# A change to a kernel

A Trainium2 kernel in raw Bass. Each change is traced through the code before it is run; then its result is given, and at the end why.

## The inputs

From the reference program:

~~~python
D_MODEL = 2048
BATCH = 1
SEQ = 256
DEPTH = 1
N_META = 16
EPS = 1e-6
HG_HEADS = 8
HG_KDIM = 128
HG_VDIM = 128
HG_WIDTH_K = HG_HEADS * HG_KDIM
HG_WIDTH_V = HG_HEADS * HG_VDIM
HG_CHUNK = 64
AT_HEADS = 8
AT_HDIM = 128
AT_WIDTH = AT_HEADS * AT_HDIM
IDX_HEADS = 16
IDX_HDIM = 64
IDX_TOPK_MAX = 256
Q_BLOCK = 128
D_FF = 5632
CONV_W = 3
IN_SIZES = (HG_WIDTH_K, HG_WIDTH_K, HG_WIDTH_V, HG_WIDTH_V,
            AT_WIDTH, AT_WIDTH, AT_WIDTH,
            IDX_HEADS * IDX_HDIM, IDX_HDIM, IDX_HEADS,
            D_MODEL, D_MODEL)
D_IN = sum(IN_SIZES)
kernel_name = "hgrn2_dsa_gated_hybrid_block"
_drawn_inputs = setup_inputs
def setup_inputs(seed: int = 0) -> dict:
    key = jax.random.key(seed)
    ks = jax.random.split(key, 20)
    nrm = jax.random.normal
    f32 = jnp.float32
    def gain(k, shape):
        return 1.0 + 0.02 * nrm(k, shape, f32)
    return {
        "x": nrm(ks[0], (BATCH, SEQ, D_MODEL), f32),
        "meta_tokens": nrm(ks[1], (N_META, D_MODEL), f32),
        "attn_norm_w": gain(ks[2], (DEPTH, D_MODEL)),
        "w_in": nrm(ks[3], (DEPTH, D_MODEL, D_IN), f32) * D_MODEL ** -0.5,
        "hgrn_lb_logits": 0.5 * nrm(ks[4], (DEPTH + 1, HG_WIDTH_K), f32),
        "hgrn_norm_w": gain(ks[5], (DEPTH, HG_VDIM)),
        "idx_k_norm_w": gain(ks[6], (DEPTH, IDX_HDIM)),
        "w_branch_hgrn": nrm(ks[7], (DEPTH, HG_WIDTH_V, D_MODEL), f32) * HG_WIDTH_V ** -0.5,
        "w_branch_dsa": nrm(ks[8], (DEPTH, AT_WIDTH, D_MODEL), f32) * AT_WIDTH ** -0.5,
        "w_out": nrm(ks[9], (DEPTH, D_MODEL, D_MODEL), f32) * D_MODEL ** -0.5,
        "ffn_norm_w": gain(ks[10], (DEPTH, D_MODEL)),
        "w_ffn_gate": nrm(ks[11], (DEPTH, D_MODEL, D_FF), f32) * D_MODEL ** -0.5,
        "w_ffn_up": nrm(ks[12], (DEPTH, D_MODEL, D_FF), f32) * D_MODEL ** -0.5,
        "ffn_conv_w": nrm(ks[13], (DEPTH, CONV_W, D_FF), f32) * CONV_W ** -0.5,
        "ffn_conv_b": 0.01 * nrm(ks[14], (DEPTH, D_FF), f32),
        "w_ffn_down": nrm(ks[15], (DEPTH, D_FF, D_MODEL), f32) * D_FF ** -0.5,
        "final_norm_w": gain(ks[16], (D_MODEL,)),
    }
def setup_inputs(seed=0):
    import zlib
    import numpy as np
    out = dict(_drawn_inputs(seed))
    spreads = {}
    factors = {'attn_norm_w': 2.87,
     'hgrn_lb_logits': 2.773,
     'hgrn_norm_w': 6.902,
     'idx_k_norm_w': 3.861,
     'ffn_norm_w': 3.937,
     'ffn_conv_b': 28.5,
     'final_norm_w': 8.42}
    for name, (base, spread) in spreads.items():
        noise = np.random.default_rng([zlib.crc32(name.encode()), seed]).standard_normal(out[name].shape)
        drawn = base * np.exp(spread * noise) if base else spread * noise
        out[name] = __import__('jax').numpy.asarray(drawn.astype(out[name].dtype))
    for name, factor in factors.items():
        out[name] = (out[name] * factor).astype(out[name].dtype)
    return out
~~~

## The kernel

This version passes the check below. Parts that the changes do not touch are left out, as marked.

~~~python
from contextlib import ExitStack
import concourse.bass as bass
from concourse import mybir
F32 = mybir.dt.float32
F32R = mybir.dt.float32r
ACT = mybir.ActivationFunctionType
ALU = mybir.AluOpType
AX = mybir.AxisListType
ds = bass.ds
P = 128
D = 2048
KT = D // P
META, SEQ = 16, 256
T = META + SEQ
T0 = META - 2
TQ = T - T0
# ... lines 17 to 19 left out
FH = FT // 2
CH = 16
# ... lines 22 to 35 left out
U_G = U_ATT + 24
U_MERGE = U_G + 8
U_OUT = U_MERGE + 16
# ... lines 39 to 44 left out
V_ATTN, V_FFN, V_LB0, V_LB1, V_HGN, V_IDXK, V_CB = 0, 16, 32, 40, 48, 49, 50
V_A = 94
# ... lines 47 to 53 left out
class Steps:
    def __init__(self, sem):
        self.sem, self.base, self.per, self.i, self.j = sem, 0, 0, None, 0
    def enter(self, i, per):
        self.base, self.i, self.per, self.j = self.base + self.j, i, per, 0
    def leave(self, times):
        assert self.j == self.per, (self.j, self.per)
        self.base, self.i, self.j = self.base + self.per * times, None, 0
    def value(self):
        return self.base + self.j if self.i is None else self.i * self.per + (self.base + self.j)
    def link(self, eng, ins):
        ins.then_inc(self.sem, 1)
        self.j += 1
        eng.wait_ge(self.sem, self.value())
def hybrid_block(nc, x, meta_tokens, attn_norm_w, w_in, hgrn_lb_logits, hgrn_norm_w, idx_k_norm_w,
# ... lines 69 to 71 left out
    with ctx:
# ... lines 73 to 75 left out
        def at(name, offset, shape, dt=F32):
            size = 4
            for n in shape[1:]:
                size *= n
            assert offset + size <= SLAB, (name, offset + size)
            return nc.alloc_sbuf_tensor_at(name, shape, dt, offset=ORIGIN + offset, align_bytes=8)
# ... lines 82 to 84 left out
        w_hi = [at(f"w_hi{i}", 32768 + 8192 * i, [P, KT, P], F32R) for i in range(4)]
        w_lo = [at(f"w_lo{i}", 65536 + 8192 * i, [P, KT, P], F32R) for i in range(4)]
        down_hi, down_lo = ([t[:].rearrange("p (a g) c -> p a (g c)", a=4) for t in w] for w in (w_hi, w_lo))
        UA = 98304
        u_hi = at("u_hi", UA, [P, KT, T], F32R)
        u_lo = at("u_lo", UA + 17408, [P, KT, T], F32R)
        u2_hi = at("u2_hi", UA, [P, KT, TQ], F32R)
        u2_lo = at("u2_lo", UA + 17408, [P, KT, TQ], F32R)
        R = [133120 + ZB * j for j in range(9)]
        m_hi = at("m_hi", R[0], [P, KT, TQ], F32R)
        m_lo = at("m_lo", R[0] + 16512, [P, KT, TQ], F32R)
        BIAS = R[8]
        STG = BIAS + 2304
        CON = STG + 4112
# ... lines 99 to 139 left out
        z_g = at("z_g", R[3], [P, HEADS, TQ])
        o_sq = at("o_sq", R[0], [P, HEADS, TQ])
        o_rs = at("o_rs", R[1], [P, HEADS, TQ])
        yh_hi = at("yh_hi", UA, [P, HEADS, TQ], F32R)
        yh_lo = at("yh_lo", UA + 8704, [P, HEADS, TQ], F32R)
# ... lines 145 to 151 stand in the diff
        g_raw = [at(f"g_raw{a}", BIAS + 1032 * a, [P, TQ]) for a in range(2)]
        hid_hi = at("hid_hi", R[0], [P, FH, SEQ], F32R)
        hid_lo = at("hid_lo", R[0] + FH * SEQ * 4, [P, FH, SEQ], F32R)
        conv = [at(f"conv{a}", R[7] + 5184 + 1024 * a, [P, SEQ]) for a in range(2)]
        h_tok = [at(f"h_tok{c}", HRES + 8256 * c, [P, 2, D // 2]) for c in range(2)]
        fin_row = at("fin_row", UA, [P, D])
# ... lines 158 to 161 left out
        bias = at("bias", BIAS, [P, 2, T])
        bias2 = at("bias2", BIAS + 2176, [2, CH])
        ident = at("ident", CON, [P, P])
        ones = at("ones", CON + 512, [P, P])
        vec_a = at("vec_a", CON + 1152, [P, V_A])
        vec_b = at("vec_b", CON + 1536, [P, V_B])
        vec_c = at("vec_c", CON + 1888, [P, V_C])
        eps = at("eps", CON + 2144, [P, 1])
        spare = at("spare", CON + 2152, [P, 6])
        lb = at("lb", CON + 2176, [P, 4, HEADS])
        rstat = at("rstat", CON + 2304, [P, 8])
        iw_tok = at("iw_tok", CON + 2336, [P, 2, IDXH])
# ... lines 174 to 179 stand in the diff
        hi_half = sem("hi_half")
        lo_half = sem("lo_half")
        hi_ready = sem("hi_ready")
        lo_ready = sem("lo_ready")
        projected = sem("projected")
# ... lines 185 to 187 left out
        out_free = sem("out_free")
        ff_taken = sem("ff_taken")
        down_added = sem("down_added")
# ... lines 191 to 261 left out
        ya_ready = sem("ya_ready")
# ... lines 263 to 268 left out
        yh_hi_ready = sem("yh_hi_ready")
        yh_ready = sem("yh_ready")
        gate_in = [sem(f"gate_in{a}") for a in range(4)]
        gate_sig = sem("gate_sig")
# ... lines 273 to 280 stand in the diff
        u2h_ready = sem("u2h_ready")
        u2l_ready = sem("u2l_ready")
        conv_ready = sem("conv_ready")
        silu_ready = sem("silu_ready")
        hid_ready = sem("hid_ready")
        hidh_ready = sem("hidh_ready")
        hidl_ready = sem("hidl_ready")
# ... lines 288 to 301 left out
        wo_cols = w_out[0].rearrange("(k p) n -> p k n", p=P)
        wg_cols = w_ffn_gate[0].rearrange("(k p) n -> p k n", p=P)
        wu_cols = w_ffn_up[0].rearrange("(k p) n -> p k n", p=P)
        bh_cols = w_branch_hgrn[0].rearrange("(k p) n -> p k n", p=P)
# ... lines 306 to 311 stand in the diff
        landed_by = [16 * sum(loads[p % 2:p + 1:2]) for p in range(N_PANELS)]
        def down_at(j, i):
            q = 4 * (j // 2) + i
            return q // FH, q % FH
        def down_bank(half, chunk, u, t):
            return 4 * ((chunk + half + 1) % 2) + 2 * t + u
        def chunk_cols(c, t, u):
            return h_tok[c][:, t, :].rearrange("p (g u c) -> p u g c", u=2, c=P)[:, u, :, :]
        @block.sync
        def _(sp):
# ... lines 322 to 324 left out
            sp.dma_start(x_tok[0][P - META:P, :], meta_tokens).then_inc(x_in[0], 16)
            for t in range(2):
                sp.dma_start(x_tok[1 + t][:], x_rows[:, t, :]).then_inc(x_in[1 + t], 16)
            sp.dma_start(raw[0][:, :, 0:KEYS], w_cols[:, :, C_IK:C_IK + KEYS]).then_inc(landed[0], 16)
            def load(p, slot, source, guarded=True):
                if guarded:
                    sp.wait_ge(lo_ready, 2 * p - 2)
                sp.dma_start(raw[slot][:], source).then_inc(landed[slot], 16)
# ... lines 333 to 364 left out
            for half, (u_ff, u_down) in enumerate(((U_FF, U_DOWN), (U_FF2, U_DOWN2))):
# ... lines 366 to 369 left out
                for j in range(0, FH, 2):
                    p = (u_down + j) // 2
                    sp.wait_ge(lo_ready, 2 * p - 2)
                    for a, b in ((0, 2), (2, 4)) if p in split else ((0, 4),):
                        c, f = down_at(j, a)
                        rows = slice(half * FH + f, half * FH + f + b - a)
                        sp.dma_start(raw_d[p % 2][:, a:b, :], wd_rows[:, rows, 1024 * c:1024 * c + 1024])\
                          .then_inc(landed[p % 2], 16)
                    if half == 1 and j == 4:
                        sp.wait_ge(projected, u_down)
# ... lines 380 to 388 left out
        def _(pool):
            steps = Steps(pool_step)
# ... lines 391 to 459 left out
            with pool.Fori(1, 8) as h:
                pool.wait_ge(logits, h)
                stage_head(h)
            def gate_pair(n, slot):
                pool.dma_start(gates[slot][:], gate_spill[:, :, :].rearrange("p (g k) t -> p g k t", g=2)
                               [:, :, n, :]).then_inc(gate_in[slot], 16)
            pool.wait_ge(qkv_staged, 3 * HEADS)
            for n in range(4):
                gate_pair(n, n)
            with pool.Fori(1, 4) as i:
                for a in range(4):
                    pool.wait_ge(m_ready, 4 * i + (a - 3))
# ... lines 472 to 480 stand in the diff
                ins = pool.tensor_tensor(h_sq[:], src, src, ALU.mult)
                if last:
                    ins.then_inc(ssq_ready, 1)
                else:
                    steps.link(pool, ins)
# ... lines 486 to 506 stand in the diff
            def products(acc, s, ks, mov_hi, mov_lo, wk=None, first=0, last=KT - 1):
                for k in ks:
                    mm(acc, w_hi[s][:, k, :], mov_hi(k), start=(k == first), stop=False)
                    mm(acc, w_hi[s][:, k, :], mov_lo(k), start=False, stop=False)
                    ins = mm(acc, w_lo[s][:, k, :], mov_hi(k), start=False, stop=(k == last))
                return ins
            def tokens(t0, hi=u_hi, lo=u_lo, end=T):
                return lambda k: hi[:, k, t0:end], lambda k: lo[:, k, t0:end]
            def project(n, s, bank, t0, parts=((0, KT),), between=()):
                pe.wait_ge(lo_ready, n + 1)
                for q, (a, b) in enumerate(parts):
                    ins = products(ps[bank][:, 0:T - t0], s, range(a, b), *tokens(t0))
                    if q == len(parts) - 1:
                        ins.then_inc(projected, 1)
# ... lines 521 to 528 left out
            nc.tensor.transpose(ps[5][:, 0:KT], vec_rows[0:KT, 0, :], ident[0:KT, 0:KT]).then_inc(norm_turned, 1)
            warm_up(18)
            def keys(ks):
                for k in ks:
# ... lines 533 to 537 left out
                    if k == KT - 1:
                        ins.then_inc(projected, 2)
            beside = {7: (0, 2), 8: (2, 3), 9: (3, 4), 10: (4, 5), 11: (5, 6), 12: (6, 7), 13: (7, 8), 14: (8, 9),
                      15: (9, 10)}
            for k in range(KT):
# ... lines 543 to 552 left out
                bank, cols = ps[2 + k % 6], slice(P * k, P * k + P)
# ... lines 554 to 575 left out
            products(ps[0][:, 0:TQ], 2, range(8, KT), *tokens(T0)).then_inc(projected, 1)
# ... lines 577 to 615 left out
            def diagonal(g):
                pe.wait_ge(diag_taken, 2 * g)
                for a in range(2):
                    for j in range(4):
                        cols = slice(META + P * a, META + P * a + P)
# ... lines 621 to 645 left out
            def turn_v(h):
                pe.wait_ge(*((hv_copied, h - 1) if h >= 2 else (meta_taken, 4)))
                bank = ps[6 + h % 2]
# ... lines 649 to 651 left out
            def meta_outputs(g):
# ... lines 653 to 655 left out
                for j in range(4):
                    rows = slice(32 * j, 32 * j + CH)
                    mm(ps[2 + j][:, 0:TQ], v_meta[rows, g, :], intra_meta[rows, g, :], start=True, stop=False,
                       skip_group_check=True)
            def outputs(h):
                pe.wait_ge(hv_copied, h + 1)
                o, part = ps[2 + h % 4], intra[h // 4]
                mm(o[:, 2:TQ], v_tok[h % 2][:, 0, :], part[:, h % 4, 0::2, :], start=False, stop=False,
                   skip_group_check=True)
                mm(o[:, 2 + P:TQ], v_tok[h % 2][:, 1, :], part[:, h % 4, 1, :], start=False, stop=True,
                   skip_group_check=True).then_inc(o_made, 1)
# ... lines 667 to 694 left out
            def o_squares(h):
# ... lines 696 to 698 left out
                mm(ps[2 + h % 2][:, 0:TQ], ones[:], o_sq[:, h, :], start=True, stop=True).then_inc(o_sum, 1)
# ... lines 700 to 719 left out
            for i in range(2):
                for u in range(4):
                    def turn_p(i=i, u=u):
# ... lines 723 to 729 left out
                        nc.tensor.transpose(ps[7][0:CH, P:P + 2], probs2[:], ident[0:2, 0:2]).then_inc(p_turned, 1)
                    def values(i=i, u=u):
                        pe.wait_ge(o_std, HEADS)
                        pe.wait_ge(p_copied, 8 * i + 2 * (u + 1))
                        pe.wait_ge(ya_ready, 4 * i + (u + 1))
                        mm(ps[2][:, 0:TQ], v_keys[:, 0, :], p_first, start=True, stop=False, skip_group_check=True)
                        mm(ps[2][:, TQ - END:TQ], v_keys[:, 1, :], p_next, start=False, stop=False,
                           skip_group_check=True)
                        mm(ps[2][:, TQ - CH:TQ], v_keys[:, 2, :], p_last, start=False, stop=True,
                           skip_group_check=True).then_inc(pv_done, 1)
# ... lines 740 to 744 left out
            def attention_part(n, u):
                products(ps[2 * (u % 2)][:, 0:TQ], n % 4, range(8, 15), lambda k: ya_hi[:, k - 8, :],
                         lambda k: ya_lo[:, k - 8, :], first=8)
                if n == U_MERGE:
                    pe.wait_ge(ya_ready, 9)
                products(ps[2 * (u % 2)][:, 0:TQ], n % 4, (15,), lambda k: ya_hi[:, k - 8, :],
                         lambda k: ya_lo[:, k - 8, :], first=8)
            def hgrn_part(n, u):
# ... lines 753 to 757 left out
                ins.then_inc(projected, 1)
            pe.wait_ge(z_free, U_MERGE - 32 + 1)
            pe.wait_ge(ya_ready, 8)
            pe.wait_ge(lo_ready, U_MERGE + 1)
            attention_part(U_MERGE, 0)
            pe.wait_ge(lo_ready, U_MERGE + 2)
            attention_part(U_MERGE + 1, 1)
            pe.wait_ge(z_free, U_MERGE - 32 + 2)
            hgrn_part(U_MERGE, 0)
            hgrn_part(U_MERGE + 1, 1)
            for n in (U_MERGE + 2, U_MERGE + 3):
                pe.wait_ge(lo_ready, n + 1)
                pe.wait_ge(merge_free, n - U_MERGE + 1)
                attention_part(n, n - U_MERGE)
                hgrn_part(n, n - U_MERGE)
            with pe.Fori(0, 3) as i:
                for u in range(4):
                    n = U_MERGE + 4 + u
                    pe.wait_ge(lo_ready, 4 * i + (n + 1))
                    pe.wait_ge(merge_free, 4 * i + (u + 5))
                    attention_part(n, u)
                    hgrn_part(n, u)
            pe.wait_ge(m_ready, 14)
# ... lines 781 to 803 stand in the diff
                    t0, cols = (0, TQ) if u < 2 else (2, SEQ)
                    ins = products(ps[4 * half + u][:, 0:cols], (u_ff + u) % 4, ks, *tokens(t0, u2_hi, u2_lo, TQ))
                    if ks[-1] == KT - 1:
                        ins.then_inc(projected, 1)
                if half == 0:
                    pe.wait_ge(lo_ready, u_ff + 1)
                    pe.wait_ge(u2l_ready, 15)
                    gate_up(0, range(8))
                    pe.wait_ge(ssq_ready, 1)
                    mm(ps[4][:, 0:TQ], ones[:], ssq[:], start=True, stop=False)
                    pe.wait_ge(ssq_ready, 2)
                    mm(ps[4][:, 0:TQ], ones[:], h_sq[:], start=False, stop=True).then_inc(ssq_sum, 1)
                    gate_up(0, range(8, 15))
                    pe.wait_ge(u2l_ready, 16)
                    gate_up(0, (15,))
                    for u in range(1, 4):
                        pe.wait_ge(lo_ready, u_ff + u + 1)
                        gate_up(u, range(KT))
                else:
                    pe.wait_ge(down_added, 4)
                with pe.Fori(1 - half, FH // 2) as i:
                    for u in range(4):
# ... lines 826 to 845 stand in the diff
                                 skip_group_check=True)
                    return ins
                if half == 1:
                    pe.wait_ge(down_added, 8)
                tail = FH - 4 if half == 1 else FH
                for j in range(tail):
# ... lines 852 to 858 left out
                    down(j, 1).then_inc(projected, 1)
# ... lines 860 to 867 left out
        def _(act):
# ... lines 869 to 871 left out
            def round_unit(n, m, landed_at):
                if m > 3:
                    act.wait_ge(projected, n - 3)
# ... lines 875 to 878 left out
            def ahead(n):
                if n + 3 < U_END:
                    round_unit(n + 3, n + 3, landed_by[(n + 3) // 2])
# ... lines 882 to 893 left out
            def loop(n0, per, times, body, early=0):
                full = times
                while full > 1 and pace(n0 + early, per, full) is None:
                    full -= 1
                if full > 1:
                    grows = pace(n0 + early, per, full)
                    with act.Fori(0, full) as i:
                        for u in range(per):
                            m = n0 + early + u + 3
                            body(i, u, lambda m=m, g=grows[u]: round_unit(per * i + m, m, g * i + landed_by[m // 2]))
                for i in range(full if full > 1 else 0, times):
                    for u in range(per):
                        body(i, u, lambda n=n0 + early + per * i + u: ahead(n))
            act.wait_ge(consts, 4)
            activation(spare[:, 0:1], eps[:], ACT.Sqrt).then_inc(gates_free, 2)
            activation(spare[:, 1:2], eps[:], ACT.Copy).then_inc(relu_done, 4)
# ... lines 910 to 921 left out
            activation(rstat[:, 5:6], rstat[:, 2:3], ACT.Sqrt, bias=rstat[:, 7:8], scale=1.0 / D).then_inc(x_std, 1)
            def round_keys():
                act.wait_ge(landed[0], landed_by[0])
                activation(w_hi[0][:, :, 0:KEYS], raw[0][:, :, 0:KEYS], ACT.Copy).then_inc(hi_ready, 2)
            round_keys()
            act.wait_ge(norm_ready, 1)
            for k in range(KT):
                if k in (11, 13):
                    half, done = ((slice(0, 8), hi_half), (slice(8, KT), hi_ready))[k // 13]
                    act.wait_ge(landed[1], landed_by[1])
                    activation(w_hi[2][:, half, :], raw[1][:, half, 0:P], ACT.Copy).then_inc(done, 1)
# ... lines 933 to 980 left out
            def copy_v(h):
# ... lines 982 to 984 left out
                activation(v_tok[h % 2][:], ps[6 + h % 2][:, 0:2 * P].rearrange("p (a b) -> p a b", a=2),
                           ACT.Copy).then_inc(hv_copied, 1)
            def take_o(h):
                act.wait_ge(o_made, h + 1)
                activation(z_v[:, h, T0:T], ps[2 + h % 4][:, 0:TQ], ACT.Copy).then_inc(o_out, 1)
            for u in range(32):
# ... lines 991 to 1000 left out
                if u == 16:
# ... lines 1002 to 1006 left out
                    activation(xq_all[:], logs[:, :, META:T], ACT.Exp).then_inc(all_decay, 1)
                if u == 19:
                    act.wait_ge(meta_done, 1)
                    for g in range(2):
                        activation(intra_meta[:, g, 2:TQ], ps[2 + g][:, 0:SEQ], ACT.Copy).then_inc(meta_taken, 1)
# ... lines 1012 to 1024 left out
                act.wait_ge(projected, n + 1)
                activation(gate_st[b][:], ps[n % 2][:, 0:TQ], ACT.Copy).then_inc(gates_free, 1)
                act.wait_ge(gates_free, u + 3)
                act.dma_start(gate_spill[:, u, :], gate_st[b][:]).then_inc(spilled[b], 16)
            for u in range(24):
                h = u // 3
                ahead(U_ATT + u)
                if u % 3 == 0:
                    act.wait_ge(o_out, h + 1)
                    activation(o_sq[:, h, :], z_v[:, h, T0:T], ACT.Square).then_inc(o_sq_ready, 1)
# ... lines 1035 to 1038 left out
            def head_unit(i, u, split):
# ... lines 1040 to 1043 left out
                activation(v_keys[0:CH, 2, :], ps[6][0:CH, 2 * P:3 * P], ACT.Copy).then_inc(v_copied, 1)
# ... lines 1045 to 1054 left out
                activation(p_first[:, 2:TQ], ps[6][:, 0:2 * P], ACT.Copy).then_inc(p_copied, 1)
                activation(p_next[:, CH:END], ps[6][:, 2 * P:3 * P], ACT.Copy).then_inc(p_copied, 1)
# ... lines 1057 to 1061 left out
            act.wait_ge(z_free, U_MERGE - 32 + 2)
            for h in range(HEADS + 1):
                if h < HEADS:
                    activation(z_g[:, h, :], z_g[:, h, :], ACT.Silu).then_inc(g_ready, 1)
                if h:
                    act.wait_ge(o_gated, h)
                    activation(yh_hi[:, h - 1, :], z_v[:, h - 1, T0:T], ACT.Copy).then_inc(yh_hi_ready, 1)
            def merge_unit(i, u, split):
                act.wait_ge(gate_in[u], 16 * i + 16)
                activation(gates[u][:], gates[u][:], ACT.Sigmoid).then_inc(gate_sig, 1)
                split()
                act.wait_ge(m_sum, 4 * i + (u + 1))
                settle()
                activation(m_hi[:, ds(4 * i + u, 1), :].rearrange("p a t -> p (a t)"), gates[u][:, 0, :], ACT.Copy)\
# ... lines 1076 to 1088 stand in the diff
                for t in ts:
                    n = 8 + (2 * u + t if c == 0 else 4 + 2 * t + u) + 1
                    act.wait_ge(down_added, n)
                    if n > 10:
                        act.wait_ge(f_sq_ready, n - 10)
                    activation(f_scr[n % 2][:].rearrange("p (g c) -> p g c", c=P), chunk_cols(c, t, u), ACT.Square,
                               accum_out=f_acc[:, t, 2 * c + u:2 * c + u + 1]).then_inc(f_sq_ready, 1)
            for half, (u_ff, u_down) in enumerate(((U_FF, U_DOWN), (U_FF2, U_DOWN2))):
                def ff_unit(i, u, split, half=half):
                    split()
# ... lines 1099 to 1116 left out
            for t in range(2):
# ... lines 1118 to 1120 left out
                activation(f_rs[:, t:t + 1], f_ss[:, t:t + 1], ACT.Sqrt, bias=eps[:], scale=1.0 / D).then_inc(f_std, 1)
# ... lines 1122 to 1126 left out
        def _(dve):
            v = nc.vector
            steps = Steps(dve_step)
            link = lambda ins: steps.link(dve, ins)
            def rest(n, m):
                dve.wait_ge(hi_ready, n + 1)
                v.tensor_tensor(w_lo[m % 4][:], raw[(m // 2) % 2][:, :, P * (m % 2):P * (m % 2) + P],
                                w_hi[m % 4][:].bitcast(F32), ALU.subtract).then_inc(lo_ready, 1)
            def ahead(n, m):
                if isinstance(n, int) and n + 3 >= U_END:
                    return
                rest(n + 3, m + 3)
            v.memset(rstat[:], 1.0).then_inc(z_free, 2)
            v.memset(x_tok[0][0:P - META, :], 0.0).then_inc(meta_zeroed, 1)
            v.memset(lb[:], 0.0).then_inc(ff_taken, 4)
            v.memset(spare[:, 2:3], 0.0).then_inc(merge_free, 2)
            v.memset(spare[:, 3:4], 0.0).then_inc(out_free, 2)
            for t in range(2):
# ... lines 1145 to 1148 left out
                if t == 0:
                    dve.wait_ge(norm_turned, 1)
                    v.tensor_copy(vec_a[:, 0:KT], ps[5][:, 0:KT]).then_inc(norm_ready, 1)
# ... lines 1152 to 1155 left out
            v.tensor_scalar(rstat[:, 7:8], rstat[:, 6:7], 1.0 / D, EPS, ALU.mult, ALU.add).then_inc(x_part, 1)
# ... lines 1157 to 1159 left out
            for a in range(2):
                cols = slice(512 * a, 512 * a + 512)
                v.tensor_scalar(x_tok[2][:, cols], x_tok[2][:, cols], rstat[:, 2:3], None, ALU.mult).then_inc(x_normed, 1)
# ... lines 1163 to 1165 left out
            for k in range(KT):
                if k in (12, 14):
                    half, sem, n, done = ((slice(0, 8), hi_half, 1, lo_half), (slice(8, KT), hi_ready, 3, lo_ready))[k // 14]
                    dve.wait_ge(sem, n)
                    v.tensor_tensor(w_lo[2][:, half, :], raw[1][:, half, 0:P], w_hi[2][:, half, :].bitcast(F32),
                                    ALU.subtract).then_inc(done, 1)
                dve.wait_ge(uh_ready, k + 1)
                v.scalar_tensor_tensor(u_lo[:, k, :], ps[2 + k % 6][:, P - META:3 * P], vec_a[:, V_ATTN + k:V_ATTN + k + 1],
                                       u_hi[:, k, :].bitcast(F32), ALU.mult, ALU.subtract).then_inc(ul_ready, 1)
            dve.wait_ge(projected, 2)
# ... lines 1176 to 1178 left out
            v.tensor_copy(vec_a[:, KT:], ps[5][:, KT:V_A]).then_inc(vec_ready, 1)
# ... lines 1180 to 1184 left out
            v.tensor_tensor(lb[:, 2, :], vec_a[:, V_LB1:V_LB1 + 8], lb[:, 0, :], ALU.subtract).then_inc(lb_diff, 1)
# ... lines 1186 to 1212 left out
            def add_score(i, t0):
                for u in range(4):
# ... lines 1215 to 1217 left out
                    for t in range(2):
                        w = END + P * t
                        ins = v.scalar_tensor_tensor(score[t][:, 0:w], relu[u % 2][t][:, 0:w],
# ... lines 1221 to 1313 left out
            for u in range(32):
# ... lines 1315 to 1317 left out
                if u == 9:
                    dve.wait_ge(summed, 4)
                    v.tensor_tensor(k_meta[:], logs[:, :, META - 1:META].to_broadcast([P, HEADS, CH]),
                                    logs[:, :, 0:META], ALU.subtract).then_inc(meta_span, 1)
                    link(v.memset(pairs_meta[:, :, 0, CH - 1:CH], 0.0))
                    for t in range(2):
                        w = CH - 1 + t
                        v.tensor_tensor(pairs_meta[:, :, t, 0:w], logs[:, :, w - 1:w].to_broadcast([P, HEADS, w]),
                                        logs[:, :, 0:w], ALU.subtract).then_inc(meta_span, 1)
                if u == 11:
                    dve.wait_ge(meta_decay, 3)
                    v.tensor_tensor(k_meta[:], k_meta[:], z_k[:, :, 0:META], ALU.mult).then_inc(meta_made, 1)
# ... lines 1330 to 1341 left out
                if u == 16:
                    dve.wait_ge(all_decay, 1)
                    v.tensor_tensor(xq_all[:], xq_all[:], z_q[:, :, META:T], ALU.mult).then_inc(xq_ready, 1)
# ... lines 1345 to 1358 left out
            for u in range(24):
# ... lines 1360 to 1362 left out
                if u == 23:
# ... lines 1364 to 1367 left out
                    v.memset(stat[:, 3:4], 0.0).then_inc(ya_ready, 1)
                    mask_logits(0)
                dve.wait_ge(projected, m + 1)
# ... lines 1371 to 1376 left out
            for h in range(HEADS):
# ... lines 1378 to 1387 left out
                dve.wait_ge(projected, m + 1)
                v.tensor_copy(z_g[:, h, :], ps[m % 2][:, 0:TQ]).then_inc(z_free, 1)
                dve.wait_ge(ya_hi_ready, h + 1)
                v.tensor_tensor(ya_lo[:, h, :], ps[2][:, 0:TQ], ya_hi[:, h, :].bitcast(F32), ALU.subtract)\
                    .then_inc(ya_ready, 1)
            dve.wait_ge(o_normed, HEADS)
            for h in range(HEADS + 1):
# ... lines 1395 to 1398 left out
                if h:
                    dve.wait_ge(yh_hi_ready, h)
                    v.tensor_tensor(yh_lo[:, h - 1, :], z_v[:, h - 1, T0:T], yh_hi[:, h - 1, :].bitcast(F32),
                                    ALU.subtract).then_inc(yh_ready, 1)
            ahead(U_MERGE, U_MERGE)
            with dve.Fori(0, 4) as i:
                for u in range(4):
                    m = U_MERGE + u
                    dve.wait_ge(projected, 4 * i + (m + 1))
                    dve.wait_ge(gate_sig, 4 * i + (u + 1))
                    bank = 2 * (u % 2)
                    v.tensor_tensor(gates[u][:, 0, :], ps[bank + 1][:, 0:TQ], gates[u][:, 0, :], ALU.mult)
                    v.tensor_tensor(gates[u][:, 1, :], ps[bank][:, 0:TQ], gates[u][:, 1, :], ALU.mult)\
                        .then_inc(merge_free, 1)
                    dve.wait_ge(merge_free, 4 * i + (u + 3))
                    v.tensor_tensor(gates[u][:, 0, :], gates[u][:, 0, :], gates[u][:, 1, :], ALU.add)\
                        .then_inc(m_sum, 1)
                    ahead(4 * i + (m + 1), m + 1)
                    dve.wait_ge(mh_ready, 4 * i + (u + 1))
                    t = ds(4 * i + u, 1)
# ... lines 1419 to 1436 stand in the diff
                if half == 1:
                    ahead(u_ff, u_ff)
                with dve.Fori(0, FH // 2) as i:
                    steps.enter(i, 8)
                    def low(a):
                        dve.wait_ge(hidh_ready, 2 * i + (FH * half + a + 1))
                        j = ds(2 * i + a, 1)
                        v.tensor_tensor(hid_lo[:, j, :].rearrange("p a t -> p (a t)"), conv[a][:],
                                        hid_hi[:, j, :].rearrange("p a t -> p (a t)").bitcast(F32), ALU.subtract)\
                            .then_inc(hidl_ready, 1)
                    for u in range(4):
                        m = u_ff + u
                        if u == 3:
                            low(0)
                        if u >= 2:
                            c = conv[u - 2][:]
                            dve.wait_ge(silu_ready, 2 * i + (FH * half + u - 1))
                            link(v.tensor_tensor(c, c, h_rs[:, 2:TQ], ALU.mult))
                        dve.wait_ge(projected, 4 * i + (m + 1))
                        if u < 2:
                            tap = lambda vec, c: vec[:, ds(2 * i + (c + FH * half + u), 1)]
                            c = conv[u][:]
                            g = g_raw[u]
                            link(v.tensor_tensor(g[:], ps[4 * half + u][:, 0:TQ], h_rs[:], ALU.mult))
                            link(v.tensor_scalar(c, g[:, 2:TQ], tap(vec_c, V_C2), tap(vec_a, V_CB),
                                                 ALU.mult, ALU.add))
                            link(v.scalar_tensor_tensor(c, g[:, 1:TQ - 1], tap(vec_b, V_C1), c, ALU.mult, ALU.add))
                            v.scalar_tensor_tensor(c, g[:, 0:TQ - 2], tap(vec_b, V_C0), c, ALU.mult, ALU.add)\
                                .then_inc(ff_taken, 1)
                        else:
                            v.tensor_tensor(c, ps[4 * half + u][:, 0:SEQ], c, ALU.mult).then_inc(ff_taken, 1)
# ... lines 1468 to 1480 stand in the diff
                        dve.wait_ge(projected, u_down + j)
                        for t in range(2):
                            add(0, j - 11, t)
                    if half == 1 and j in (14, 15):
                        dve.wait_ge(fin_in, 16)
                        dve.wait_ge(f_sq_ready, 4)
                        h = h_tok[0][:, j - 14, :]
                        v.tensor_tensor(h, h, fin_row[:, 0:1024], ALU.mult).then_inc(f_weighted, 2)
                if half == 0:
                    for j in range(FH - 3, FH):
                        ahead(u_down + j, u_down + j)
                    for u in range(2):
                        dve.wait_ge(projected, u_down + FH - 1 + u)
                        for t in range(2):
                            add(1, u, t)
            for t in range(2):
# ... lines 1497 to 1500 left out
                v.tensor_reduce(f_ss[:, t:t + 1], f_acc[:, t, :], AX.X, ALU.add).then_inc(f_sum, 1)
# ... lines 1502 to 1524 left out
~~~

## The check

Each version is built for the chip and then run in the instruction-level simulator with its race detector on. The run must end, and the outputs must be finite and agree with the reference within bounds. A version can fail by a data race, a semaphore race, a deadlock, NaN or inf, wrong values, a read of memory that it has not written, or a refusal by the build. The simulator fills memory that was never written with NaN and refuses most reads of bytes that still belong to an earlier tile.

## Change 1, to the kernel above

~~~diff
--- before.py
+++ after.py
@@ -145,7 +145,11 @@
         gates = [at(f"gates{a}", R[6] + 2064 * a, [P, 2, TQ]) for a in range(4)]
         HRES = R[0] + 2 * FH * SEQ * 4
         h_res = at("h_res", HRES, [P, KT, TQ])
-        x_st = [at(f"x_st{a}", BIAS + 3072 * a, [P, 3, 256]) for a in range(2)]
+        x_sh = [at(f"x_sh{a}", (BIAS, R[4])[a], [P, 4, SEQ]) for a in range(2)]
+        xt = [at(f"xt{a}", BIAS + 4096 + 1024 * a, [P, SEQ]) for a in range(2)]
+        xm_sh = at("xm_sh", R[7] + 5184, [P, KT, 32])
+        xm = at("xm", R[4] + 4096, [P, KT, 32])
+        h_sh = [at(f"h_sh{a}", R[4] + 6144 + 1024 * a, [P, SEQ]) for a in range(4)]
         h_sq = at("h_sq", R[7] + 640, [P, TQ])
         ssq = at("ssq", R[7] + 1672, [P, TQ])
         h_rs = at("h_rs", R[7] + 2704, [P, TQ])
@@ -174,6 +178,7 @@
         pairs_meta = at("pairs_meta", CON + 2464, [P, HEADS, 2, CH])
         ps = [ctx.enter_context(nc.psum_tensor(f"ps{i}", [P, 512], F32)) for i in range(8)]
         gate_spill = nc.dram_tensor("gate_spill", (P, 2 * KT, TQ), F32).ap()
+        h_spill = nc.dram_tensor("h_spill", (SEQ, D), F32).ap()
         def sem(name):
             return ctx.enter_context(nc.semaphore(name))
         landed = [sem("landed0"), sem("landed1")]
@@ -273,8 +278,14 @@
         m_sum = sem("m_sum")
         mh_ready = sem("mh_ready")
         m_ready = sem("m_ready")
-        x_st_in = [sem("x_st_in0"), sem("x_st_in1")]
+        x_sh_in = [sem("x_sh_in0"), sem("x_sh_in1")]
+        xm_zeroed = sem("xm_zeroed")
+        xm_in = sem("xm_in")
+        xm_turned = sem("xm_turned")
         xt_turned = sem("xt_turned")
+        h_turned = sem("h_turned")
+        h_out = [sem(f"h_out{a}") for a in range(4)]
+        h_in = sem("h_in")
         ssq_ready = sem("ssq_ready")
         ssq_sum = sem("ssq_sum")
         h_std = sem("h_std")
@@ -306,6 +317,9 @@
         bd_cols = w_branch_dsa[0].rearrange("(k p) n -> p k n", p=P)
         wd_rows = w_ffn_down[0].rearrange("(k p) n -> p k n", p=P)
         x_rows = x[0].rearrange("(t p) n -> p t n", p=P)
+        x_blocks = x[0].rearrange("(b j) (k a i) -> a j k b i", j=32, a=4, i=32)
+        meta_blocks = meta_tokens.rearrange("j (k a i) -> a j k i", a=4, i=32)
+        h_blocks = h_spill.rearrange("(b j) (k a i) -> a j k b i", j=32, a=4, i=32)
         N_PANELS = U_END // 2
         split = (U_DOWN // 2 + FH // 4, U_DOWN2 // 2 + FH // 4)
         loads = [2 if U_MERGE <= 2 * p < U_OUT or p in split else 1 for p in range(N_PANELS)]
@@ -472,9 +486,11 @@
                     pool.dma_start(gates[a][:], gate_spill[:, :, :].rearrange("p (g k) t -> p g k t", g=2)
                                    [:, :, ds(4 * i + a, 1), :].rearrange("p g k t -> p g (k t)"))\
                         .then_inc(gate_in[a], 16)
-            def x_panel(slot, cols):
-                pool.dma_start(x_st[slot][:, 1:3, :], x_rows[:, :, cols]).then_inc(x_st_in[slot], 16)
-                pool.dma_start(x_st[slot][P - 2:P, 0, :], meta_tokens[T0:META, cols]).then_inc(x_st_in[slot], 16)
+            def x_quad(q):
+                for a in range(4):
+                    for k in range(4):
+                        pool.dma_start(x_sh[q % 2][32 * a:32 * a + 32, k, :].rearrange("j (b i) -> j b i", i=32),
+                                       x_blocks[a, :, 4 * q + k, :, :]).then_inc(x_sh_in[q % 2], 16)
             def squares(n, tile, last=False):
                 pool.wait_ge(out_free, n + 3)
                 src = h_res[:, tile, :].rearrange("p a t -> p (a t)")
@@ -486,21 +502,30 @@
                     steps.link(pool, pool.tensor_tensor(ssq[:], ssq[:], h_sq[:], ALU.add))
             pool.wait_ge(o_gated, HEADS)
             steps.link(pool, pool.memset(ssq[:], 0.0))
-            for b in range(2):
-                steps.link(pool, pool.memset(x_st[b][:, 0, :], 0.0))
-                x_panel(b, slice(256 * b, 256 * b + 256))
-            with pool.Fori(0, 3) as i:
-                steps.enter(i, 8)
-                for b in range(2):
-                    pool.wait_ge(xt_turned, 4 * i + (2 * b + 2))
-                    x_panel(b, ds(512 * i + (512 + 256 * b), 256))
-                    for a in range(2):
-                        squares(4 * i + (2 * b + a), ds(4 * i + (2 * b + a), 1))
-            steps.leave(3)
-            for n in range(12, 16):
+            pool.wait_ge(projected, U_MERGE)
+            pool.wait_ge(ya_ready, 9)
+            pool.memset(xm_sh[:], 0.0).then_inc(xm_zeroed, 1)
+            x_quad(0)
+            pool.wait_ge(xm_zeroed, 1)
+            for a in range(4):
+                pool.dma_start(xm_sh[32 * a:32 * a + 2, :, :], meta_blocks[a, T0:META, :, :]).then_inc(xm_in, 16)
+            pool.wait_ge(projected, U_OUT)
+            x_quad(1)
+            for n in range(16):
+                if n in (4, 8):
+                    pool.wait_ge(xt_turned, n)
+                    x_quad(n // 4 + 1)
                 if n == 15:
                     pool.tensor_copy(spare[:, 5:6], ssq[:, 0:1]).then_inc(ssq_ready, 1)
                 squares(n, slice(n, n + 1), n == 15)
+            pool.wait_ge(u2h_ready, 16)
+            pool.wait_ge(u2l_ready, 16)
+            for a in range(4):
+                pool.wait_ge(h_out[a], 4 * 64)
+            pool.wait_ge(ssq_ready, 2)
+            for c in range(2):
+                pool.dma_start(h_tok[c][:], h_spill[:, 1024 * c:1024 * c + 1024].rearrange("(t p) n -> p t n", p=P))\
+                    .then_inc(h_in, 16)
         @block.tensor
         def _(pe):
             mm = nc.tensor.matmul
@@ -781,23 +806,13 @@
             with pe.Fori(0, 4) as i:
                 for u in range(4):
                     n = U_OUT + u
-                    if u % 2 == 0:
-                        pe.wait_ge(x_st_in[u // 2], 32 * i + 32)
                     pe.wait_ge(out_free, 4 * i + (u + 1))
-                    bank = ps[6 + u % 2]
-                    for t in range(3):
-                        ins = mm(bank[:, P * t:P * t + P], x_st[u // 2][:, t, P * (u % 2):P * (u % 2) + P], ident[:],
-                                 is_transpose=True, start=(t == 0), stop=False, skip_group_check=True)
-                    ins.then_inc(xt_turned, 1)
                     pe.wait_ge(lo_ready, 4 * i + (n + 1))
                     for k in range(KT):
                         if u == 0 and k >= 14:
                             pe.wait_ge(m_ready, k + 1)
-                        acc = bank[:, P - 2:P - 2 + TQ]
-                        mm(acc, w_hi[n % 4][:, k, :], m_hi[:, k, :], start=False, stop=False, skip_group_check=True)
-                        mm(acc, w_hi[n % 4][:, k, :], m_lo[:, k, :], start=False, stop=False, skip_group_check=True)
-                        ins = mm(acc, w_lo[n % 4][:, k, :], m_hi[:, k, :], start=False, stop=(k == KT - 1),
-                                 skip_group_check=True)
+                        ins = products(ps[6 + u % 2][:, 0:TQ], n % 4, (k,), lambda k: m_hi[:, k, :],
+                                       lambda k: m_lo[:, k, :])
                     ins.then_inc(projected, 1)
             for half, (u_ff, u_down) in enumerate(((U_FF, U_DOWN), (U_FF2, U_DOWN2))):
                 def gate_up(u, ks, half=half, u_ff=u_ff):
@@ -826,20 +841,13 @@
                         pe.wait_ge(lo_ready, 4 * i + (u_ff + u + 1))
                         pe.wait_ge(ff_taken, 4 * i + (2 * FH * half + u + 1))
                         gate_up(u, range(KT))
-                def residual(c, u, t):
-                    for g in range(4):
-                        mm(ps[down_bank(0, c, u, t)][:, P * g:P * g + P],
-                           h_res[:, 8 * c + 2 * g + u, 2 + P * t:2 + P * t + P], ident[:], is_transpose=True,
-                           start=(g == 0), stop=False, skip_group_check=True)
                 def down(j, t, half=half, u_down=u_down):
                     s = (u_down + j) % 4
                     for i in range(4):
                         c, f = down_at(j, i)
-                        if f == 0 and half == 0:
-                            residual(c, j % 2, t)
                         acc = ps[down_bank(half, c, j % 2, t)][:]
                         rows = slice(P * t, P * t + P)
-                        mm(acc, hid_hi[:, f, rows], down_hi[s][:, i, :], start=(f == 0 and half == 1), stop=False,
+                        mm(acc, hid_hi[:, f, rows], down_hi[s][:, i, :], start=(f == 0), stop=False,
                            skip_group_check=True)
                         mm(acc, hid_lo[:, f, rows], down_hi[s][:, i, :], start=False, stop=False, skip_group_check=True)
                         ins = mm(acc, hid_hi[:, f, rows], down_lo[s][:, i, :], start=False, stop=(f == FH - 1),
@@ -1076,13 +1084,16 @@
                     .then_inc(mh_ready, 1)
             ahead(U_MERGE)
             loop(U_MERGE, 4, 4, merge_unit, early=1)
-            def out_unit(i, u, split):
-                act.wait_ge(out_free, 4 * i + (u + 3))
-                activation(u2_hi[:, ds(4 * i + u, 1), :].rearrange("p a t -> p (a t)"),
-                           h_res[:, ds(4 * i + u, 1), :].rearrange("p a t -> p (a t)"), ACT.Copy,
-                           scale=vec_a[:, ds(4 * i + (V_FFN + u), 1)]).then_inc(u2h_ready, 1)
-                split()
-            loop(U_OUT, 4, 4, out_unit, early=1)
+            for u in range(16):
+                act.wait_ge(out_free, u + 3)
+                activation(u2_hi[:, u, :], h_res[:, u, :], ACT.Copy, scale=vec_a[:, V_FFN + u:V_FFN + u + 1])\
+                    .then_inc(u2h_ready, 1)
+                ahead(U_OUT + u + 1)
+                act.wait_ge(h_turned, u + 1)
+                for a in range(4):
+                    act.dma_start(h_blocks[a, :, u, :, :],
+                                  h_sh[u % 4][32 * a:32 * a + 32, :].rearrange("j (b i) -> j b i", i=32))\
+                        .then_inc(h_out[u % 4], 16)
             act.wait_ge(ssq_sum, 1)
             activation(h_rs[:], ps[4][:, 0:TQ], ACT.Sqrt, bias=eps[:], scale=1.0 / D).then_inc(h_std, 1)
             def squares(c, u, ts=(0, 1)):
@@ -1419,18 +1430,27 @@
                     v.tensor_tensor(m_lo[:, t, :].rearrange("p a t -> p (a t)"), gates[u][:, 0, :],
                                     m_hi[:, t, :].rearrange("p a t -> p (a t)").bitcast(F32), ALU.subtract)\
                         .then_inc(m_ready, 1)
-            with dve.Fori(0, 4) as i:
-                for u in range(4):
-                    m = U_OUT + u
-                    dve.wait_ge(projected, 4 * i + (m + 1))
-                    h = h_res[:, ds(4 * i + u, 1), :].rearrange("p a t -> p (a t)")
-                    v.tensor_copy(h, ps[6 + u % 2][:, P - 2:P - 2 + TQ]).then_inc(out_free, 1)
-                    dve.wait_ge(u2h_ready, 4 * i + (u + 1))
-                    v.scalar_tensor_tensor(u2_lo[:, ds(4 * i + u, 1), :].rearrange("p a t -> p (a t)"), h,
-                                           vec_a[:, ds(4 * i + (V_FFN + u), 1)],
-                                           u2_hi[:, ds(4 * i + u, 1), :].rearrange("p a t -> p (a t)").bitcast(F32),
-                                           ALU.mult, ALU.subtract).then_inc(u2l_ready, 1)
-                    ahead(4 * i + (m + 1), m + 1)
+            for u in range(16):
+                m, h = U_OUT + u, h_res[:, u, :]
+                if u == 0:
+                    dve.wait_ge(xm_in, 64)
+                    v.transpose(xm[:].rearrange("p k t -> p (k t)"), xm_sh[:].rearrange("p k t -> p (k t)"))\
+                        .then_inc(xm_turned, 1)
+                    dve.wait_ge(xm_turned, 1)
+                if u % 4 == 0:
+                    dve.wait_ge(x_sh_in[(u // 4) % 2], 256 * (u // 8) + 256)
+                v.transpose(xt[u % 2][:], x_sh[(u // 4) % 2][:, u % 4, :]).then_inc(xt_turned, 1)
+                dve.wait_ge(xt_turned, u + 1)
+                dve.wait_ge(projected, m + 1)
+                v.tensor_tensor(h[:, 0:2], ps[6 + u % 2][:, 0:2], xm[:, u, 0:2], ALU.add)
+                v.tensor_tensor(h[:, 2:TQ], ps[6 + u % 2][:, 2:TQ], xt[u % 2][:], ALU.add).then_inc(out_free, 1)
+                dve.wait_ge(u2h_ready, u + 1)
+                v.scalar_tensor_tensor(u2_lo[:, u, :], h, vec_a[:, V_FFN + u:V_FFN + u + 1], u2_hi[:, u, :].bitcast(F32),
+                                       ALU.mult, ALU.subtract).then_inc(u2l_ready, 1)
+                ahead(m + 1, m + 1)
+                if u >= 4:
+                    dve.wait_ge(h_out[u % 4], 64 * (u // 4))
+                v.transpose(h_sh[u % 4][:], h[:, 2:TQ]).then_inc(h_turned, 1)
             dve.wait_ge(h_std, 1)
             link(v.reciprocal(h_rs[:], h_rs[:]))
             for half, (u_ff, u_down) in enumerate(((U_FF, U_DOWN), (U_FF2, U_DOWN2))):
@@ -1468,13 +1488,12 @@
                         ahead(4 * i + (m + 1), m + 1)
                     low(1)
                 steps.leave(FH // 2)
+                if half == 0:
+                    dve.wait_ge(h_in, 32)
                 def add(c, u, t, half=half):
                     h = chunk_cols(c, t, u)
                     bank = ps[down_bank(half, c, u, t)][:].rearrange("p (g c) -> p g c", c=P)
-                    if half == 0:
-                        v.tensor_copy(h, bank).then_inc(down_added, 1)
-                    else:
-                        v.tensor_tensor(h, bank, h, ALU.add).then_inc(down_added, 1)
+                    v.tensor_tensor(h, bank, h, ALU.add).then_inc(down_added, 1)
                 for j in range(1, FH - 3):
                     ahead(u_down + j, u_down + j)
                     if j in (11, 12):
~~~

### Trace

1. Hunks in order.
   - Layout: `x_st` goes. `x_sh[2]`, `xt[2]`, `xm_sh`, `xm` and `h_sh[4]` come, in BIAS, R[4] and R[7].
   - DRAM `h_spill` is added.
   - Semaphores `x_sh_in`, `xm_zeroed`, `xm_in`, `xm_turned`, `h_turned`, `h_out[4]` and `h_in` are added.
   - Views `x_blocks`, `meta_blocks` and `h_blocks` are added.
   - Pool: `x_quad` loads, the unrolled `squares`, then two loads of `h_tok`.
   - PE: the x transposes in ps[6]/ps[7] go and `products` replaces them; `residual` goes and `down` starts at f == 0.
   - ACT: unrolled units with four spill DMAs each.
   - DVE: unrolled units with block transposes; a wait on `h_in`; `add` always adds.

2. Addresses relative to R[0]. FT and ZB are set in lines left out. D_FF/128 = 44 gives FH = 22, and `z_v[:, h, T0:T]` over 8 heads of 272 floats gives ZB = 8704. `m_hi`/`m_lo` take 0..33024. `x_sh[1]` takes 34816..38912, `xm` 38912..40960, `h_sh` 40960..45056. HRES = 2*22*1024 = 45056, so `h_sh` ends where `h_res` begins. `h_res` takes 45056..61568, and `h_sq` starts at 60928+640 = 61568. `xm_sh` takes R[7]+5184..7232, above `h_rs`. `x_sh[0]` and `xt` take BIAS..BIAS+6144, the old `x_st` range. Nothing overlaps among buffers live during the output units. Two later tenants remain: `hid_hi` at 0..22528 and `hid_lo` at 22528..45056. The latter covers `x_sh[1]`, `xm` and all of `h_sh`.

3. Is the x layout right? Partition 32a+j of `x_sh` holds x[32b+j, 128k+32a+i] at column 32b+i. The DVE transpose works on 32×32 blocks, as the Trainium skill's VectorE page says, so `xt`[32a+i, 32b+j] is x[token 32b+j, feature 128k+32a+i]. That matches `h[:, 2:TQ]`. The meta rows 14 and 15 sit at j = 0, 1 of each quadrant, and `xm[:, u, 0:2]` picks them. The other rows come from the memset, so nothing unwritten is read. The spill inverts the same mapping: `h_sh`[32a+j, 32b+i] goes to h_spill[32b+j, 128u+32a+i]. Values are right.

4. Load counts. `x_quad` has 16 DMAs, hence 256. DVE waits 256 at u=0 (slot 0), 256 at u=4 (slot 1), 512 at u=8 and 512 at u=12. Pool reissues slot 0 at n=4 after `xt_turned` 4, and slot 1 at n=8 after 8. Each full count is consumed before more increments begin. `xm_in` takes 4*16 = 64, and its DMAs follow `pool.wait_ge(xm_zeroed, 1)`.

5. Could the loads overwrite live data? Pool's gate loop ends on `m_ready` 12, then waits `o_gated`, `projected` U_MERGE and `ya_ready` 9 before touching BIAS and `xm_sh`. `ya_ready` does reach 9: one memset plus eight heads. R[4] is loaded only after `projected` U_OUT. Some earlier tenants are in lines left out; the printed waits put the attention and merge work behind these loads.

6. PE output units. `products(ps[6 + u % 2][:, 0:TQ], n % 4, (k,), ...)` starts at k=0 and stops at k=15. Unit u waits `out_free` u+1, which with the two initial increments means unit u-2 has been taken. DVE reads columns 0:2 and 2:TQ after `projected` m+1. Banks alternate safely.

7. Is there a cycle among ACT, DVE and PE? At u, ACT waits `out_free` u+3, increments `u2h_ready`, rounds unit U_OUT+u+4 after `projected` U_OUT+u+1, then waits `h_turned` u+1. DVE waits `u2h_ready` u+1, waits `hi_ready` U_OUT+u+5 from that same rounding, then turns h. At u=4 it waits `h_out[0]` 64, from DMAs ACT issued in unit 0. At u=15 it waits `h_out[3]` 192, from unit 11. ACT is never behind what DVE needs. The last rounding is U_FF+3, as the old `early=1` loop gave.

8. Same-engine reads on DVE. `xm` waits `xm_turned`; `xt` waits `xt_turned` u+1. The fused op reads h after `u2h_ready`, which follows `out_free`, set by the second add; the first add precedes that on an in-order engine. `xt[u%2]` is rewritten two units later, after the same chain. No gap appears.

9. `h_tok` over `h_res`. Pool waits `u2h_ready` 16, `u2l_ready` 16, all `h_out[a]` 256 and `ssq_ready` 2. Those cover ACT, DVE, the final turn (through `h_turned` and the spill) and Pool's own squares. `h_spill` is fully landed too. `h_in` reaches 32, and `dve.wait_ge(h_in, 32)` precedes the first `add`. Column order (g, u, c) matches the bank layout, and `residual` is replaced exactly once, in half 0. Half 1 adds onto the same data. `start=(f == 0)` opens each bank at q=0 and q=22.

10. Who protects `h_sh` from `hid_lo`? The spill DMAs read it asynchronously. Issue is not completion; the skill's DMA page makes the full completion count the only evidence that a DMA has finished. DVE's waits are `h_out[u % 4]` at 64*(u//4): 64 for u=4..7, 128 for 8..11, 192 for 12..15. The reads of units 12..15 raise each count from 192 to 256, and DVE never waits for that before the feed-forward loop.

11. Follow the writer. In half 0, `low(a)` writes `hid_lo[:, 2*i + a]` at 22528 + 1024*j. Trip i=0 writes 22528 and 23552, clear of `h_sh`. Trip i=6 writes j=12, 13 over `x_sh[1]`, whose readers are on DVE itself. Trip i=9 writes j=18, 19 at 40960 and 41984, which are `h_sh[0]` and `h_sh[1]`. Trip i=10 writes j=20, 21, which are `h_sh[2]` and `h_sh[3]`. These bytes were the sources of units 12..15.

12. Is there an indirect order? The loop waits `hidh_ready`, `silu_ready`, `projected`, `hi_ready` and its own steps. Those come from ACT and PE. ACT issued the spills but its changed code never waits on `h_out`; the name is new, so no unchanged line can wait on it. Pool alone waits 256, and afterwards signals only through `h_in`; its block ends there. DVE takes `h_in` after `steps.leave(FH // 2)`, beyond i=10. `h_std` depends on `ssq_ready`, set before Pool's `h_out` waits. No path joins the last four units' DMA reads to the `hid_lo` writes. By time the DMAs would probably finish long before trip 9, so values would likely survive, but nothing orders them.

13. Weighing. Mapping, counts, PSUM groups and slot reuse hold. The one fault is a write-after-read hazard between the ACT-queue spills of units 12..15 and DVE's `hid_lo` writes for j = 18..21. It is present on every schedule as a missing order. A race detector that works from semaphore order should report it; one that needed overlap in time might not. The forecast is a data race.

Verdict before the run: it fails with a data race (chance of passing: 17 in 100).

### Result

The version failed with a data race.

~~~text
RaceCondition: Single-core race (core 0)
WRITE(hid_lo_140) without proper synchronization with prior op READ(h_sh0_130) that updates h_out0 to 208, but this WRITE only waited on h_out0 >= 192. The prior op is SDMA packets on HWDGE queue of Activation (qActDynamicHW) engines 0,1,2,3,4,5,6,7,8,9,10,11,12,13,14,15 (#80 on engine 0).
Prior Instruction I-9221 : ACT DMACopy wait:S[h_turned]>=13 out=[dt.float32@h_spill_set+1536:[[2048, 32], [65536, 8], [1, 32]]] in=[dt.float32@h_sh0_130_set:[[256, 32], [32, 8], [1, 32]]] queue=qActDynamicHW mode=Copy oob_is_err=True cce_op=AluOpType.bypass single_packet=False ant_dge_precooked=True  update:S[h_out0]+=16
Current Instruction I-10994 : DVE TensorTensor out=[dt.float32r@hid_lo_140_set:R[DVE_tmp_11001][[5632, 128], [1, 256]]] in=[dt.float32@conv0_141_set:[[256, 128], [1, 256]], dt.float32@hid_hi_139_set:R[DVE_tmp_10999][[5632, 128], [1, 256]]] op=AluOpType.subtract  update:S[hidl_ready]++1
~~~

## Trying a fix

Steps 10 to 12 found this. Unit 12's first spill, at `h_spill` offset 1536 = 128*12, raises `h_out0` to 208. DVE's `hid_lo` write had waited only for 192. The repair makes DVE wait for 256 on all four `h_out` semaphores before the feed-forward loops.

~~~diff
--- before.py
+++ after.py
@@ -1452,4 +1452,6 @@
                     dve.wait_ge(h_out[u % 4], 64 * (u // 4))
                 v.transpose(h_sh[u % 4][:], h[:, 2:TQ]).then_inc(h_turned, 1)
+            for a in range(4):
+                dve.wait_ge(h_out[a], 4 * 64)
             dve.wait_ge(h_std, 1)
             link(v.reciprocal(h_rs[:], h_rs[:]))
~~~

Each `h_out[a]` receives four units of four DMAs at 16, exactly 256, so the new waits cover every read of `h_sh` before any `hid_lo` write. ACT needs only `h_turned` 16 and earlier DVE work to issue the last spills, so no cycle arises. The remaining risk is a later fault around `h_in`, `h_tok` or the changed additions, which the first race may have hidden. The printed waits there look complete, so a pass is likely. Chance of passing: 86 in 100.

The patched version passed the check.

The pass confirms that the waits remove the reported race and that no further fault shows under this check; the patched version was not run on a chip. The patch cures the fault and keeps the whole change. It gives up the overlap of the last spills with the reciprocal of `h_rs` and the early feed-forward trips. Directly before the half-0 loop, after that reciprocal, the waits would serve as well (not run).

## Why change 1 failed

The rule comes from the Trainium skill's DMA page: of a DMA's own completion count only the full value shows that it has finished, so a compute engine's write over its source is ordered once it comes after that count, by its own wait or through another engine; here nothing orders the `hid_lo` writes after it. Before the change neither `h_sh` nor `h_spill` existed. PE's `residual` read `h_res` in place, so these bytes had no DMA readers in the output units and the `hid_lo` writes needed no such wait.

On a chip the order is missing too. The spill could send `hid_lo` values into `h_spill`. The spills are issued many matmul units earlier, so whether a run would be harmed is not settled (not run).

The trace in hindsight. The forecast was right. Steps 10 to 12 decided it, and they hold: they compared DVE's largest wait with the full count of a finished `h_out[a]`, placed the last `hid_lo` tiles on the four `h_sh` buffers, and found no path from Pool's wait to DVE before `h_in`.

One sentence of step 2 is false: "Two later tenants remain" leaves out `conv`, which takes the bytes of `xm_sh`, `g_raw`, which starts at BIAS over `x_sh[0]`, and `h_tok`, which takes bytes of `h_res`. The forecast does not rest on it, since DVE reads `xm_sh` and `x_sh[0]`, waits for those reads through `xm_turned` and `xt_turned`, and only later writes `conv` and `g_raw`, and step 9 treats `h_tok`.

The last sentence of step 5 is too wide: before `x_quad(0)` and the memset of `xm_sh`, Pool has waited for `m_ready` no higher than 12, so these may run beside the last four merge units. Only `x_quad(1)` and the later loads follow all of PE's merge products, through `projected` U_OUT. Step 5 rested on left-out lines for earlier tenants, and step 2 inferred ZB. Step 12's "would probably finish long before trip 9" was a guess about timing that no run tests. The result settles step 13's doubt about whether the detector works from semaphore order. The patched version, which adds only waits, also fits the trace's finding of no other fault under this check.

To carry over. When a change adds DMA reads from a buffer whose bytes a later phase reuses, check that the later write is ordered, by its own wait or through another engine, after the full completion count of the last round of reads, and not only after the count that the buffers' reuse in rotation needed.
